# A change to a kernel

A Trainium2 kernel in raw Bass. Each change is traced through the code before it is run; then its result is given, and at the end why.

## The inputs

From the reference program:

~~~python
D_MODEL = 1024
BATCH = 1
SEQ = 256
DEPTH = 2
CHUNK = 64
HEAD_DIM = 64
ROT_DIM = HEAD_DIM // 4
ROPE_THETA = 500000.0
N_HEADS_A = 6
N_HEADS_B = 5
N_HEADS_C = 5
WIDTH_A = N_HEADS_A * HEAD_DIM
WIDTH_B = N_HEADS_B * HEAD_DIM
WIDTH_C = N_HEADS_C * HEAD_DIM
MIX_WIDTH = WIDTH_A + WIDTH_B + WIDTH_C
IDX_HEADS = 8
IDX_DIM = 64
TOPK_MAX = 256
PREV_CHUNKS = 8
BAND = (PREV_CHUNKS + 1) * CHUNK
REL_CLIP = 128
Q_BLOCK = 128
N_BRANCH = 3
FFN_HIDDEN = -(-8 * D_MODEL // (3 * 256)) * 256
RMS_EPS = 1e-6
FORGET_BIAS_LO = 2.0
FORGET_BIAS_HI = 6.0
SPLIT_SIZES = (WIDTH_A, WIDTH_A, WIDTH_A, IDX_HEADS * IDX_DIM, IDX_DIM, IDX_HEADS,
               3 * WIDTH_B, 3 * WIDTH_C, N_HEADS_C, N_BRANCH * D_MODEL)
IN_WIDTH = sum(SPLIT_SIZES)
N_MIXERS = 2
MOBA_HEADS = 16
MOBA_BLOCK = 256
MOBA_TOPK = 3
MOBA_Q_CHUNK = 32
DIL_GROUPS = ((128, 1), (512, 4), (2048, 16))
DIL_HEADS_PER_GROUP = 4
DIL_HEADS = DIL_HEADS_PER_GROUP * len(DIL_GROUPS)
DIL_BLOCK = 128
def setup_inputs(seed=0):
    out = dict(first_inputs(seed))
    for name, value in second_inputs(seed + 1).items():
        if name != "x":
            out[name + "_2"] = value
    return out
def setup_inputs(seed=0):
    import zlib
    import numpy as np
    out = dict(_drawn_inputs(seed))
    spreads = {}
    factors = {'ada_b': 3.32, 'norm1_g': 3.155}
    for name, (base, spread) in spreads.items():
        noise = np.random.default_rng([zlib.crc32(name.encode()), seed]).standard_normal(out[name].shape)
        drawn = base * np.exp(spread * noise) if base else spread * noise
        out[name] = __import__('jax').numpy.asarray(drawn.astype(out[name].dtype))
    for name, factor in factors.items():
        out[name] = (out[name] * factor).astype(out[name].dtype)
    return out
~~~

## The kernel

This version passes the check below. Parts that the changes do not touch are left out, as marked.

~~~python
from contextlib import ExitStack
import numpy as np
import concourse.bass as bass
from concourse import mybir
F32 = mybir.dt.float32
F32R = mybir.dt.float32r
I32 = mybir.dt.int32
ALU = mybir.AluOpType
ACT = mybir.ActivationFunctionType
AX_X = mybir.AxisListType.X
P = 128
S = 256
NT = S // P
# ... lines 14 to 19 left out
HA, HB, HC, HI = 6, 5, 5, 8
# ... lines 21 to 40 left out
FC = VC + HC * DH
GATE = FC + HC
# ... lines 43 to 75 left out
def constants():
# ... lines 77 to 85 left out
    parts.append(("tri", np.where(P + p <= np.arange(3 * P)[None, :], 1 / SCALE, 0.0)))
# ... lines 87 to 93 left out
    at, cols = {}, 0
    for name, a in parts:
        at[name] = (cols, cols + a.shape[1])
# ... lines 97 to 100 left out
        self.sem, self.name, self.known, self.new = sem, name, book[0], book[1]
        self.count = 0
    def mark(self, event):
        self.count += 1
        self.new[self.name, event] = self.count
        return 1
# ... lines 107 to 259 left out
        place = c["pair"] if c["kind"] == "gemm" else ("ada", c["bank"])
# ... lines 261 to 263 left out
def heads_one():
    out = [dict(kind="I", h=h, q=QI + h * DH, k=KI) for h in range(HI)]
    out += [dict(kind="B", h=h, q=QB + h * DH, k=KB + h * DH, v=VB + h * DH, o=(HA + h) * DH) for h in range(HB)]
    out += [dict(kind="C", h=h, q=QC + h * DH, k=KC + h * DH, v=VC + h * DH, o=(HA + HB + h) * DH) for h in range(HC)]
# ... lines 268 to 273 left out
def build(nc, dram, out, cat, book):
    with ExitStack() as ctx:
        program(nc, ctx, dram, out, cat, book)
def program(nc, ctx, dram, out, cat, book):
# ... lines 278 to 293 left out
        for n, i in enumerate(mine):
            i["home"], i["slot"], i["turn"] = home, n % size, n // size
            i["evicts"] = last_in.get(n % size)
            last_in[n % size] = i
    plan_at = [-(-nc.sbuf_base // 64) * 64]
    top = []
    def place(name, shape, dt=F32, at=None):
        size = int(np.prod(shape[1:])) * 4
        offset = plan_at[0] if at is None else at
        if at is None:
            plan_at[0] += -(-size // 32) * 32
        top.append(offset + size)
        t = nc.alloc_sbuf_tensor_at(name, list(shape), dt, offset=offset)
        return t, offset
    X, _ = place("x_rows", [P, NT, D])
    O, o_at = place("o_rows", [P, NT, D])
    HT, turned_at = place("turned", [P, KT, 2, S], F32R)
# ... lines 311 to 316 stand in the diff
    VEC, _ = place("row_vectors", [P, NV, CW])
    PROJ, union = place("proj_rows", [P, NT, PROJ_W])
    GATES, gates_at = place("gate_rows", [P, NT, 3 * D])
    ADA_G, _ = place("ada_units", [P, NG, UNIT_K, CW], at=gates_at)
    ADA_P, _ = place("ada_units_3", [P, NPR, UNIT_K, CW], at=union)
    assert NPR * UNIT_K * CW <= NT * PROJ_W
    AT, _ = place("turned_wide", [P, DFF // P, 2, S], F32R, at=union)
    TG, _ = place("ffn_tanh", [P, 2, NT, CW], at=union + FFN // P * 2 * S * 4)
    RT, _ = place("mlp_relu", [P, 2, NT, CW], at=union + DFF // P * 2 * S * 4)
    one_end = union + max(FFN // P * 2 * S * 4 + 2 * NT * CW * 4, NT * (PROJ_W + 3 * D) * 4)
    TGN = TG[:, :, :, :].rearrange("p a t (h s) -> p a (t h) s", s=S)
    RTN = RT[:, :, :, :].rearrange("p a t (h s) -> p (a t h) s", s=S)
    MOD, mod_at = place("mod_rows", [P, 6 * D], at=-(-one_end // 64) * 64)
    SUM_HI, _ = place("mod_rounded", [P, 6 * D], F32R, at=mod_at)
    ADA_U, _ = place("ada_units_4", [P, NU, UNIT_K, CW], at=mod_at + 6 * CW * 4)
    FIRST, _ = place("first_biases", [P, 4 * CW], at=turned_at + 4 * 2 * S * 4)
    free_at = [mod_at]
    def in_mod(name, shape):
        t, at = place(name, shape, at=free_at[0])
# ... lines 336 to 341 left out
    KEY2 = IDX[:, 0:NT * P].rearrange("p (t n) -> p t n", t=NT)
    QKV, _ = place("qkv_rows", [P, NT, 3 * D], at=union)
    RTMP, _ = place("rotary_tmp", [P, 2, CW], at=union + DFF // P * 2 * S * 4)
    QKV_END = union + NT * 3 * D * 4
    QKT2, _ = place("qk_turned_2", [P, 3, 2 * S], at=QKV_END)
    PT2, _ = place("probs_turned_2", [P, 6, 3 * P], at=QKV_END + 3 * 2 * S * 4)
    SM2, sm2_at = place("scores_2", [P, MOBA_H, 3 * P], at=QKV_END + 3 * 2 * S * 4 + 6 * 3 * P * 4)
    assert sm2_at + MOBA_H * 3 * P * 4 <= union + DFF // P * 2 * S * 4
    plan_at[0] = -(-max(top) // 64) * 64
    SM, _ = place("scores", [P, 3, 3 * P])
    PT, pt_at = place("probs_turned", [P, 2, 3 * P])
    MB, mb_at = place("bias_masks", [P, HB, S])
    CM, cm_at = place("forget_masks", [P, HC, 3 * P])
    WHOLE, _ = place("branch_turned", [P, 4, 2, S], F32R, at=o_at)
    MIXED, _ = place("mixed_turned", [P, 2, 2, S], F32R, at=mb_at)
    assert 4 * 2 * S * 4 <= NT * D * 4 and mb_at + 2 * 2 * S * 4 <= cm_at
    BT = [WHOLE[:, 0], WHOLE[:, 1], MIXED[:, 0], MIXED[:, 1], WHOLE[:, 2], WHOLE[:, 3]]
# ... lines 359 to 365 stand in the diff
    POS, _ = place("positions_int", [P, NT], I32)
    RB, _ = place("rel_rows", [DEPTH * HB, 2 * REL + 1], at=cm_at)
    RE, _ = place("rel_extended", [DEPTH * HB, 3 * P], at=cm_at + 2048)
    assert max(top) <= nc.sbuf_usable_end, (max(top), nc.sbuf_usable_end)
    scratch = nc.dram_tensor("rel_scratch", [DEPTH * HB, 3 * P], F32)
    def con(name):
        a, b = cat[name]
        return CON[:, a:b]
    used = [0]
    def small(n):
        used[0] += n
        assert used[0] <= 420
        return SMALL[:, used[0] - n:used[0]]
    COND, CT = small(KT), small(KT)
    POSF, ANG, KR, RED, COS, SIN = (small(NT), *(small(NT * 8) for _ in range(5)))
    MAX8 = small(16)
    FIRST_SHIFT, ZA, ZU, ZL, LF, F8 = (small(NT * HC) for _ in range(6))
# ... lines 383 to 388 left out
    BANK = [ctx.enter_context(nc.psum_tensor(f"bank{i}", [P, CW], F32)) for i in range(8)]
    SB_ = (4, 5)
    TQ, TP = 6, 7
    ZN, ZE, ZD = (BANK[TP][:, 3 * P + n * NT * HC:3 * P + (n + 1) * NT * HC] for n in range(3))
    ONE = dict(score=1, turn=3, weigh=3, qk=QKT, pt=PT, n_pt=2, n_qk=2, tp=(TP,) * (HI + HB + HC + HA - 2) + SB_)
    HALF = DIL_H // 2
# ... lines 395 to 401 left out
    def probs_banks(i, p):
        if (i, p) == (0, 2):
            return value_banks(i, 0)
        return SB_ if p % 2 else (TP, TQ)
# ... lines 406 to 409 left out
    def group_bank(s):
        return BANK[value_banks(1, 0)[0] if s else TP]
# ... lines 412 to 416 left out
    N_HEADS = HI + HB + HC + HA
# ... lines 418 to 457 left out
    forget = signal("forget")
# ... lines 459 to 496 left out
    def _(sp):
        sp.dma_start(COND, dram["c"].rearrange("b (p k) -> (b p) k", p=P)).then_inc(c_in, 16)
        sp.dma_start(CON[:, 0:n_early], dram["constants"][:, 0:n_early]).then_inc(const_in, 16)
        for item in stream:
            if item["kind"] == "vec":
# ... lines 502 to 508 left out
                sp.dma_start(VEC[:, n % NV, 0:ncols], row.to_broadcast([P, ncols])).then_inc(vec_in[n % NV], 16)
# ... lines 510 to 515 left out
            if item["kind"] == "ada":
# ... lines 517 to 521 left out
                if (l, c, i) == (0, 4, 0):
                    sp.dma_start(CON[:, n_early:n_const], dram["constants"][:, n_early:n_const]).then_inc(late_const_in, 16)
# ... lines 524 to 528 left out
            else:
# ... lines 530 to 538 left out
                if key == dil_at:
                    sp.wait_ge(masked.sem, masked.at((DEPTH - 1, HI + HB + HC - 1)))
                    a0, b0 = cat["dil0"][0], cat["dil2"][1]
                    sp.dma_start(DILM[:, :, :], dram["constants"][:, a0:b0].rearrange("p (g k) -> p g k", g=3)).then_inc(dil_in, 16)
# ... lines 543 to 551 left out
    def _(pool):
        first_gate = by_key["gate", 0, 0]["units"][0]["index"]
        pooled = [i for i in ada_ring if i["home"] == "mod"]
        def modulation_sum(u):
            pool.wait_ge(ada_in["mod"][0], 16 * (u["turn"] + 1))
            total = MOD[:, u["c"] * CW:(u["c"] + 1) * CW]
            for k in range(UNIT_K):
                kt = u["i"] * UNIT_K + k
                part = ada_raw(u)[:, k, :]
                ins = pool.tensor_scalar(part if kt else total, part, COND[:, kt:kt + 1], None, ALU.mult)
                if kt:
                    ins.then_inc(pool_chain.sem, pool_chain.mark(("scaled", u["c"], kt)))
                    pool.wait_ge(pool_chain.sem, pool_chain.at(("scaled", u["c"], kt)))
                    ins = pool.tensor_tensor(total, total, part, ALU.add)
# ... lines 566 to 570 left out
        def even_pair(i, p, factor):
            for h in (2 * p, 2 * p + 1):
                for m, cols in ((2 * h, slice(S, S + P)), (2 * h + 1, slice(0, S))):
# ... lines 574 to 579 left out
        for u in (i for i in ring if i["kind"] == "w"):
# ... lines 581 to 590 left out
            for b in range(n):
                pool.tensor_tensor(LO[:, s, b, 0:w], RAW[:, u["slot"], b, 0:w], HI_[:, s, b, 0:w].bitcast(F32),
                                   ALU.subtract).then_inc(lo_ready.sem, lo_ready.mark((u["index"], b)))
# ... lines 594 to 596 left out
    def _(pe):
# ... lines 598 to 620 left out
                pe.wait_ge(drained.sem, drained.at(c["before"]))
        def unit(c, i, A, tiles=range(NT), only=None, amid=None):
            u = c["units"][i]
            if i == 0 and tiles[0] == 0 and not only and c["before"] is not None:
# ... lines 625 to 628 left out
            for m, (a, b) in enumerate(nt):
# ... lines 630 to 633 left out
                for q, (part, W) in enumerate(((0, HI_), (1, HI_), (0, LO))):
                    if q == 2:
                        pe.wait_ge(lo_ready.sem, lo_ready.at((u["index"], b)))
                    for t in tiles:
                        ins = pe.matmul(BANK[2 * c["pair"] + t][:, 0:w], (A[a] if A is BT else A[:, a])[:, part, t * P:(t + 1) * P], W[:, s, b, 0:w],
# ... lines 639 to 658 left out
                pe.wait_ge(drained.sem, drained.at(c["before"]))
            elif i == 0:
                pair_free(c)
        def turned_unit(c, i, A):
# ... lines 663 to 667 left out
            for kt in range(KT):
# ... lines 669 to 671 left out
                if added_up:
                    for part in range(2):
                        pe.matmul(bank[:, 0:S], HI_[:, s, b, at:at + P], A[:, kt, part, :], start=kt == 0 and part == 0, stop=False)
# ... lines 675 to 697 left out
        def turn_tile(tag, src, n, ready):
# ... lines 699 to 703 left out
            for j in range(4):
                ins = pe.transpose(BANK[(TQ, TP)[n % 2]][:, j * P:(j + 1) * P],
                                   src[:, t, (4 * half + j) * P:(4 * half + j + 1) * P], con("ident"))
# ... lines 707 to 739 left out
        def turn(tag, src, groups, n, ready, ntiles=KT):
# ... lines 741 to 745 left out
            for t in range(NT):
                for j in range(min(2, ntiles - 2 * g)):
                    ins = pe.transpose(BANK[(TQ, TP)[n % 2]][:, (j * NT + t) * P:(j * NT + t + 1) * P],
                                       src[:, t, (2 * g + j) * P:(2 * g + j + 1) * P], con("ident"))
# ... lines 750 to 771 left out
        def attention(tag, heads, src, weave, pipe):
# ... lines 773 to 784 left out
            def turn_head(h):
                if real(h):
# ... lines 787 to 792 left out
                    for at, cols in ((0, slice(S, S + P)), (P, slice(0, P)), (2 * P, slice(P, S))):
                        ins = pe.transpose(bank[:, at:at + P], SM[:, h % N_SM, cols], con("ident"))
                    ins.then_inc(p_in_psum.sem, p_in_psum.mark((tag, h)))
            for k in range(len(heads) + pipe["weigh"]):
                h = k - pipe["score"]
                if 0 <= h < len(heads) and h % 2 == 0:
# ... lines 799 to 805 left out
                    for n in range(2):
                        rows_ = slice(n * DH, (n + 1) * DH)
                        pe.matmul(score_bank(h + n)[:, 0:S], pipe["qk"][rows_, slot, P:S], kk[rows_, :], start=True, stop=True)
                    for n in range(2):
                        rows_ = slice(n * DH, (n + 1) * DH)
                        pe.matmul(score_bank(h + n)[:, S:S + P], pipe["qk"][rows_, slot, 0:P], kk[rows_, 0:P], start=True, stop=True)\
                            .then_inc(scored.sem, scored.mark((tag, h + n)))
                if k < len(heads) and k % 2 == 0:
# ... lines 814 to 820 left out
                    for what, at in (("q", 0), ("k", S))[:2 if with_k else 1]:
                        for t in range(NT):
                            cols = KEY2[:, t, :] if one[what] == two[what] else src[:, t, one[what]:one[what] + 2 * DH]
                            ins = pe.transpose(BANK[TQ][:, at + t * P:at + (t + 1) * P], cols, con("ident"))
# ... lines 825 to 827 left out
        def last_attention(i):
# ... lines 829 to 837 left out
            def turn_pair(p):
# ... lines 839 to 843 left out
                for what, at in (("q", 0), ("k", S)):
                    for t in range(NT):
                        ins = pe.transpose(BANK[TQ][:, at + t * P:at + (t + 1) * P], QKV[:, t, one[what]:one[what] + 2 * DH], con("ident"))
                ins.then_inc(qk_in_psum.sem, qk_in_psum.mark((tag, p)))
            def score_pair(p):
# ... lines 849 to 851 left out
                for n in range(2):
                    rows_ = slice(n * DH, (n + 1) * DH)
                    pe.matmul(BANK[SB_[n]][:, 0:S], QKT2[rows_, p % 3, P:S], QKT2[rows_, p % 3, S:2 * S], start=True, stop=True)
                for n in range(2):
                    rows_ = slice(n * DH, (n + 1) * DH)
# ... lines 857 to 861 left out
            def turn_probs(p):
# ... lines 863 to 872 left out
                for n in range(2):
# ... lines 874 to 877 left out
                    for at, cols in ((0, slice(S, S + P)), (P, slice(0, P)), (2 * P, slice(P, S))):
                        ins = pe.transpose(bank[:, at:at + P], SM2[:, h, cols], con("ident"))
# ... lines 880 to 987 left out
        def keep_running(n):
            for _ in range(n):
                pe.matmul(BANK[3][:, :], con("ident"), ada_raw(scale0["units"][0])[:, 0, :], start=True, stop=True)
# ... lines 991 to 998 left out
        for l in range(DEPTH):
# ... lines 1000 to 1026 left out
            else:
                beginning(("n1", l), O, n1_rows, HT)
            gemms(HT, until=("proj",))
            heads = heads_one()
            def weave(k, amid, l=l):
                if 3 <= k < 3 + HC + 1:
                    forget_products(l, k - 3)
                if k < 4 * N_GATE:
                    unit(by_key["gate", l, k // 4], k % 4, HT, amid=amid)
                else:
                    c, u = (((0, "C"), 0), ((0, "C"), 1), ((1, "C"), 0))[k - 4 * N_GATE]
                    branch_unit(l, *c, u)
                    amid()
            def branch_unit(l, cc, b, u):
                pe.wait_ge(turned_lo.sem, turned_lo.at((("o", l), {"C": (3, 4), "B": (1, 2), "A": (N_PAIRS - 2, N_PAIRS - 1)}[b][u])))
                unit(by_key["branch", l, cc, b], u, HT if b == "A" else BT)
            def forget_products(l, c):
                if c == 0:
                    pe.wait_ge(rows.sem, rows.at(("logf", l)))
                    pe.wait_ge(late_const_in, 16)
                    lf = LF.rearrange("p (t h) -> p t h", t=NT)
                    pe.matmul(BANK[TP][:, 0:HC], con("tri")[:, P:2 * P], lf[:, 0, :], start=True, stop=True)
                    pe.matmul(BANK[TP][:, HC:2 * HC], con("tri")[:, S:3 * P], lf[:, 0, :], start=True, stop=False)
                    pe.matmul(BANK[TP][:, HC:2 * HC], con("tri")[:, P:S], lf[:, 1, :], start=False, stop=True)\
# ... lines 1051 to 1059 stand in the diff
            branch_unit(l, 1, "C", 1)
            for cc, b in ((0, "B"), (0, "A"), (1, "B")):
                for u in range(2):
                    branch_unit(l, cc, b, u)
            ready = lambda g: (drained, ("branch", l, g // 2, "A"))
            Y = GATES[:, :, 2 * D:3 * D]
            turn(("y", l), Y, range(4), 0, ready)
            branch_unit(l, 1, "A", 0)
            turn(("y", l), Y, range(4), 1, ready)
            branch_unit(l, 1, "A", 1)
            turn_and_start(("y", l), Y, ready, AT, turned_before=2)
            sums()
            ending(AT, (("n2", l), O, n2_rows))
            beginning(("n2", l), O, n2_rows, HT)
            c = todo.pop(0)
            assert c["key"] == ("ffu", l, 0)
            for i in range(len(c["units"])):
                unit(c, i, HT)
            sums()
            first_turn = lambda l=l: turn_ffn(pe, turned, turned_lo, rows, drained, ("a", l), 0, CW // P, BANK, TQ, TP, O, con)
# ... lines 1080 to 1083 left out
        for i in range(2):
# ... lines 1085 to 1089 left out
            first_turn = lambda i=i: turn_ffn(pe, turned, turned_lo, rows, drained, ("a2", i), 0, CW // P, BANK, TQ, TP, O, con)
# ... lines 1091 to 1120 left out
    def _(act):
# ... lines 1122 to 1133 left out
        def bring_exp_table():
            act.activation(NMR[:, 0:1], con("eps")[:, 0:1], ACT.Exp)
        def prep_chunk(key, ahead=NH):
            prep(last_unit[key] + 1 + ahead)
        def turn_hi(tag, A, ntiles=KT, order=None, part=slice(None)):
            for m, g in list(enumerate(order or range(-(-ntiles // 2))))[part]:
                n = min(2, ntiles - 2 * g)
                act.wait_ge(turned.sem, turned.at((tag, g)))
                act.activation(A[:, 2 * g:2 * g + n, 0, :], BANK[(TQ, TP)[m % 2]][:, 0:n * S].rearrange("p (k s) -> p k s", k=n),
                               ACT.Copy).then_inc(turned_hi.sem, turned_hi.mark((tag, g)))
        def first_hi(half):
# ... lines 1145 to 1147 left out
            for k in (2 * g, 2 * g + 1):
                part = BANK[TP][:, k % 2 * S:(k % 2 + 1) * S]
                ins = act.activation(part, part, ACT.Identity, scale=GAINED[:, k:k + 1], bias=SHIFT[:, k:k + 1])
            ins.then_inc(act_side.sem, act_side.mark(("whole", half)))
            for g, (signal_, event) in ((2 * half, (rows, ("whole", half))), (2 * half + 1, (act_side, ("whole", half)))):
                act.wait_ge(signal_.sem, signal_.at(event))
                act.activation(HT[:, 2 * g:2 * g + 2, 0, :], BANK[(TQ, TP)[g % 2]][:, :].rearrange("p (k s) -> p k s", k=2), ACT.Copy)\
                    .then_inc(turned_hi.sem, turned_hi.mark((("n1", 0), g)))
        def unit_rows(half):
            act.wait_ge(rows.sem, rows.at("inverse root"))
            cols = slice(half * CW, (half + 1) * CW)
# ... lines 1159 to 1161 left out
        def turn_hi_ffn(tag, j, n):
            for t in range(NT):
                act.wait_ge(turned.sem, turned.at((tag, j, t)))
                act.activation(AT[:, 4 * j:4 * j + n, 0, t * P:(t + 1) * P], BANK[(TQ, TP)[t]][:, 0:n * P].rearrange("p (k s) -> p k s", k=n),
# ... lines 1166 to 1169 left out
        def turn_hi_tile(tag, A, n):
            t, half = n // 2, n % 2
            act.wait_ge(turned.sem, turned.at((tag, "tile", n)))
            act.activation(A[:, 4 * half:4 * half + 4, 0, t * P:(t + 1) * P],
                           BANK[(TQ, TP)[n % 2]][:, :].rearrange("p (k s) -> p k s", k=4), ACT.Copy)\
# ... lines 1175 to 1188 left out
        def bring_root_table(tag):
            act.activation(NMR[:, 0:1], con("eps")[:, 0:1], ACT.Sqrt).then_inc(act_chain.sem, act_chain.mark(("table", tag)))
        def root(tag, dst, src, eps, scale):
            act.wait_ge(rows.sem, rows.at(("var", tag)))
            act.activation(dst, src, ACT.Sqrt, scale=scale, bias=con("eps")[:, eps:eps + 1])\
                .then_inc(act_side.sem, act_side.mark(("root", tag)))
        def across_norm(key, tag, rms, next_tag):
# ... lines 1196 to 1198 left out
            if rms:
                act.wait_ge(act_side.sem, act_side.at(("squares", tag, 0)))
                for t in range(NT):
                    ins = act.activation(STAT[:, 4 + t:5 + t], STAT[:, t:t + 1], ACT.Identity, scale=1.0 / D, bias=con("eps")[:, 0:1])
# ... lines 1203 to 1217 left out
        def pair_hi(l, h):
            p = (h - HI) // 2
            act.wait_ge(headed.sem, headed.at((l, h)))
            for part, lo, hi in pair_parts(p):
                ins = act.activation(part[lo:hi, 0, :], BANK[ONE["tp"][h - 1]][lo:hi, 0:S], ACT.Copy)
            ins.then_inc(turned_hi.sem, turned_hi.mark((("o", l), p)))
        def even_probs(tag, h):
            act.wait_ge(rows.sem, rows.at(("inverse sums", tag, h)))
            for m, cols in ((2 * h, slice(S, S + P)), (2 * h + 1, slice(0, S))):
# ... lines 1227 to 1264 left out
        def last_attention(i):
# ... lines 1266 to 1272 left out
            def exps(p):
                for h in (2 * p, 2 * p + 1):
                    act.wait_ge(masked.sem, masked.at((tag, h)))
                    for m, cols in ((2 * h, slice(S, S + P)), (2 * h + 1, slice(0, S))):
                        ins = act.activation(SM2[:, h, cols], SM2[:, h, cols], ACT.Exp, bias=NM[:, m:m + 1], scale=-1.0, accum_out=RS[:, m:m + 1])
                    ins.then_inc(exped.sem, exped.mark((tag, h)))
            def group_exp(s):
                act.wait_ge(rows.sem, rows.at(("group_max", s)))
                part = group_bank(s)[:, 0:HALF * NT]
                act.activation(part, part, ACT.Exp, scale=-1.0).then_inc(act_side.sem, act_side.mark(("group_exp", s)))
            def evens(p):
                act.wait_ge(rows.sem, rows.at(("weighted", p // 3) if i else ("inverse sums", tag, p)))
                for h in (2 * p, 2 * p + 1):
                    act.wait_ge(exped.sem, exped.at((tag, h)))
                    for m, cols in ((2 * h, slice(S, S + P)), (2 * h + 1, slice(0, S))):
# ... lines 1288 to 1381 left out
        act.activation(RSTD, STAT[:, 0:NT], ACT.Sqrt, scale=1.0 / D, bias=con("eps")[:, 0:1])\
# ... lines 1383 to 1386 left out
        for l in range(DEPTH):
# ... lines 1388 to 1397 left out
            for j in range(N_PROJ):
                prep_chunk(("proj", l, j))
                if j == 3:
# ... lines 1401 to 1404 left out
                    act.activation(KEY2.rearrange("p t (two d) -> p t two d", two=2),
                                   PROJ[:, :, KI:KI + DH].unsqueeze(2).to_broadcast([P, NT, 2, DH]), ACT.Copy)\
# ... lines 1407 to 1418 left out
            def weave(k, l=l):
# ... lines 1420 to 1422 left out
                if k == 2:
                    act.wait_ge(rows.sem, rows.at(("zu", l)))
                    act.activation(ZL, ZU, ACT.Ln).then_inc(act_side.sem, act_side.mark(("zl", l)))
                if k == 4:
                    for h in range(HB):
                        act.wait_ge(bias_in[h], 16 * (l + 1))
                    act.activation(MB[0:CHUNK, :, 0:CHUNK], con("band")[0:CHUNK, S - CHUNK:S].unsqueeze(1).to_broadcast([CHUNK, HB, CHUNK]), ACT.Copy)\
# ... lines 1430 to 1436 left out
            turn_hi(("y", l), AT, part=slice(0, 1))
            prep_chunk(("branch", l, 1, "B"))
            turn_hi(("y", l), AT, part=slice(1, 2))
            prep_chunk(("branch", l, 1, "A"))
            turn_hi(("y", l), AT, part=slice(2, 3))
            prep_chunk(("branch", l, 1, "A"), NH + 1)
            turn_hi(("y", l), AT, part=slice(3, 4))
# ... lines 1444 to 1453 left out
            for n in range(CW // P, FFN // P):
# ... lines 1455 to 1457 left out
                gate, up = (tile_product(act, ("fft", l, n), 0), pair_banks(("fft", l, n))[1]) if l == 0 else (BANK[TQ], BANK[TP])
# ... lines 1459 to 1470 left out
        for i in range(2):
# ... lines 1472 to 1479 left out
            for n in range(CW // P, DFF // P, 2):
# ... lines 1481 to 1483 left out
                for m in (n, n + 1):
                    act.wait_ge(rows.sem, rows.at(("sum", i, m)))
                    act.activation(RTN[:, m % 4, :], BANK[(TQ, TP)[m % 2]][:, 0:S], ACT.Relu).then_inc(act_side.sem, act_side.mark(("relu tile", i, m)))
                    prep_chunk(("mit", i, n), NH - 1 if m == n else NH)
                    hidden_hi(("a2", i), m, BANK[(TQ, TP)[m % 2]][:, 0:S])
# ... lines 1489 to 1491 left out
    def _(dve):
        v = nc.vector
        step = [0]
        def link(ins):
            step[0] += 1
            ins.then_inc(chain.sem, chain.mark(step[0]))
            dve.wait_ge(chain.sem, step[0])
# ... lines 1499 to 1501 left out
        def say(ins, event):
            tell(ins, rows, event)
# ... lines 1504 to 1517 left out
        def ada_upto(n):
            while ada_done[0] < len(ada_units) and ada_units[ada_done[0]][0] < n:
# ... lines 1520 to 1524 left out
                cols = slice(u["c"] * CW, (u["c"] + 1) * CW)
# ... lines 1526 to 1543 left out
                if u["i"] == KT // UNIT_K - 1 and in_two(u["l"], u["c"]):
# ... lines 1545 to 1549 left out
                    ins = v.tensor_tensor(SUM_LO[:, low_slot[u["l"], u["c"]], :], partial, SUM_HI[:, cols].bitcast(F32), ALU.subtract)
                tell(ins, ada_used, u["index"])
        def ada_drain(key):
            _, l, c = key
            cols = slice(c * CW, (c + 1) * CW)
# ... lines 1555 to 1576 left out
        def turn_lo(tag, A, ntiles=KT, order=None, part=slice(None)):
            for m, g in list(enumerate(order or range(-(-ntiles // 2))))[part]:
                n = min(2, ntiles - 2 * g)
                dve.wait_ge(turned_hi.sem, turned_hi.at((tag, g)))
                tell(v.tensor_tensor(A[:, 2 * g:2 * g + n, 1, :], BANK[(TQ, TP)[m % 2]][:, 0:n * S].rearrange("p (k s) -> p k s", k=n),
                                A[:, 2 * g:2 * g + n, 0, :].bitcast(F32), ALU.subtract),
                    turned_lo, (tag, g))
        def turn_lo_ffn(tag, j, n):
            for t in range(NT):
                dve.wait_ge(turned_hi.sem, turned_hi.at((tag, j, t)))
                tell(v.tensor_tensor(AT[:, 4 * j:4 * j + n, 1, t * P:(t + 1) * P], BANK[(TQ, TP)[t]][:, 0:n * P].rearrange("p (k s) -> p k s", k=n),
                                AT[:, 4 * j:4 * j + n, 0, t * P:(t + 1) * P].bitcast(F32), ALU.subtract),
                    turned_lo, (tag, j, t))
        def hidden_lo(tag, n, h):
            dve.wait_ge(turned_hi.sem, turned_hi.at((tag, "hidden", n)))
            tell(v.tensor_tensor(AT[:, n, 1, :], h, AT[:, n, 0, :].bitcast(F32), ALU.subtract), turned_lo, (tag, "tile", n))
        def both_parts(to, bank):
            return v.tensor_reduce(to, bank[:, :].rearrange("p (two s) -> p s two", two=2), AX_X, ALU.add)
        def turn_lo_tile(tag, A, n):
            t, half = n // 2, n % 2
            dve.wait_ge(turned_hi.sem, turned_hi.at((tag, "tile", n)))
            part = A[:, 4 * half:4 * half + 4, :, t * P:(t + 1) * P]
            tell(v.tensor_tensor(part[:, :, 1, :], BANK[(TQ, TP)[n % 2]][:, :].rearrange("p (k s) -> p k s", k=4),
                                 part[:, :, 0, :].bitcast(F32), ALU.subtract), turned_lo, (tag, "tile", n))
        def first_columns(half):
            columns, cols = BANK[SB_[1]], slice(4 * half, 4 * half + 4)
# ... lines 1603 to 1605 left out
            say(v.scalar_tensor_tensor(GAINED[:, cols], columns[:, KT + 4 * half:KT + 4 * half + 4], 1.0, GAIN[:, cols], ALU.add, ALU.mult),
# ... lines 1607 to 1609 left out
            for k in (2 * g, 2 * g + 1):
                part = BANK[TQ][:, k % 2 * S:(k % 2 + 1) * S]
                ins = v.tensor_scalar(part, part, GAINED[:, k:k + 1], SHIFT[:, k:k + 1], ALU.mult, ALU.add)
            say(ins, ("whole", half))
            turn_lo(("n1", 0), HT, part=slice(2 * half, 2 * half + 2))
# ... lines 1615 to 1631 left out
        def across_rms(key, gain, factor, tag, coef, shift, next_tag):
            def take(t, step):
# ... lines 1634 to 1638 left out
                say(v.tensor_tensor(bank if coef is None else xs, xs, bank, ALU.add), ("x", key, t))
            def norm(t):
# ... lines 1641 to 1648 left out
                for half, bank in ((0, first), (1, second)):
                    cols = slice(half * CW, (half + 1) * CW)
                    if coef is not None:
                        say(v.scalar_tensor_tensor(O[:, t, cols], bank[:, :], RR[:, t:t + 1],
# ... lines 1653 to 1659 left out
                    else:
                        say(ins, ("h", tag, t, half))
# ... lines 1662 to 1664 left out
        def attention(tag, heads, mask_of, weave, pipe, outputs, late):
# ... lines 1666 to 1672 left out
            for k in range(len(heads) + pipe["weigh"]):
                h = k - pipe["score"] - 1
                if real(h):
                    dve.wait_ge(exped.sem, exped.at((tag, h)))
                    say(v.reciprocal(RR[:, 2 * h:2 * h + 2], RS[:, 2 * h:2 * h + 2]), ("inverse sums", tag, h))
                weave(k)
                h = k - pipe["score"]
                if 0 <= h < len(heads):
                    hd = heads[h]
                    if hd["kind"] == "I":
                        dve.wait_ge(act_side.sem, act_side.at(("keys", tag)))
                        dve.wait_ge(exped.sem, exped.at((tag, h)))
                        for t, cols in ((1, slice(0, S)), (0, slice(S, S + P))):
                            acc = IDX[:, cols]
                            if h == 0:
                                prev = con("band")[:, 0:S] if t else con("band")[:, P:S]
# ... lines 1689 to 1704 left out
        say(v.memset(FIRST[:, 2 * CW:4 * CW], 0.0), "cleared")
# ... lines 1706 to 1708 left out
        say(v.tensor_scalar(COND, COND, 0.5, None, ALU.mult), "cond")
        dve.wait_ge(const_in, 16)
        say(v.tensor_scalar(ONES_R[:, :], con("ident"), 0.0, 1.0, ALU.mult, ALU.add), "ones")
        def tables():
            dve.wait_ge(rel_in, 16)
            link(v.tensor_scalar(RE[:, 0:S], RB[:, 1:S + 1], 1 / SCALE, None, ALU.mult))
            say(v.tensor_scalar(RE[:, S:3 * P], RB[:, 2 * REL:2 * REL + 1].to_broadcast([DEPTH * HB, P]), 1 / SCALE, None, ALU.mult), "rel")
        def angles():
# ... lines 1717 to 1719 left out
            for t in range(NT):
                link(v.tensor_scalar(ANG[:, 8 * t:8 * t + 8], con("inv"), POSF[:, t:t + 1], None, ALU.mult))
# ... lines 1722 to 1732 left out
            say(v.tensor_scalar(SIN, RED, pi_in, -pi_in, ALU.min, ALU.max), "sin")
            link(v.tensor_scalar(KR, RED, float(np.pi / 2), -float(two_pi), ALU.is_gt, ALU.mult))
            link(v.scalar_tensor_tensor(RED, RED, float(np.pi / 2), KR, ALU.add, ALU.add))
            say(v.tensor_scalar(COS, RED, pi_in, -pi_in, ALU.min, ALU.max), "cos")
# ... lines 1737 to 1740 left out
        say(v.reciprocal(RR[:, 0:NT], RSTD), "inverse root")
        sums_upto(8)
        for l in range(DEPTH):
# ... lines 1744 to 1751 left out
            def tables_to_psum():
                v.tensor_copy(BANK[TP][:, 0:NT * 8], COS)
                link(v.tensor_copy(BANK[TP][:, NT * 8:2 * NT * 8], SIN))
            def rope(col, n, l, event=None):
                for t in range(NT):
                    hv = PROJ[:, t, col:col + n * DH].rearrange("p (h d) -> p h d", d=DH)
                    x1, x2 = hv[:, :, 0:8], hv[:, :, 8:16]
                    cs, sn = (BANK[TP][:, at + 8 * t:at + 8 * t + 8].unsqueeze(1).to_broadcast([P, n, 8]) for at in (0, NT * 8))
                    a, c = (BANK[TP][:, at:at + 8 * n].rearrange("p (h d) -> p h d", d=8) for at in (P, 2 * P))
# ... lines 1761 to 1765 left out
                    v.tensor_tensor(x1, a, b, ALU.subtract)
                    ins = v.tensor_tensor(x2, c, d, ALU.add)
                    if t == NT - 1 and event:
                        say(ins, event)
                    else:
                        link(ins)
            for j in range(N_PROJ):
                key = ("proj", l, j)
                if j < N_PROJ - 1:
                    before(key)
                b = vec_ready(dve, ("b_in", l, j))
                banks = product_ready(dve, key)
                for t in range(NT):
                    for at, to, m in proj_pieces(j):
                        ins = v.tensor_tensor(PROJ[:, t, to:to + m], banks[t][:, at:at + m], b[:, at:at + m], ALU.add)
                tell(ins, drained, key)
                if j == 0:
                    if l == 0:
                        dve.wait_ge(act_side.sem, act_side.at("cos"))
                    tables_to_psum()
                if j == 1:
                    rope(QA, 2 * HA, l)
                if j == 3:
# ... lines 1789 to 1794 stand in the diff
            say(v.tensor_tensor(as2(ZA), as2(ZN), z, ALU.min), ("nabs", l))
            def log_forget(step, l=l):
                if step == 0:
                    dve.wait_ge(act_side.sem, act_side.at(("ze", l)))
                    say(v.tensor_scalar(ZU, ZE, 1.0, None, ALU.add), ("zu", l))
                    link(v.scalar_tensor_tensor(ZD, ZU, -1.0, ZE, ALU.add, ALU.subtract))
                    link(v.reciprocal(ZA, ZU))
                    link(v.tensor_tensor(ZD, ZD, ZA, ALU.mult))
# ... lines 1803 to 1809 stand in the diff
                if hd["kind"] == "C":
                    return CM[:, hd["h"], 0:S], CM[:, hd["h"], S:S + P]
                return IDX[:, 0:S], IDX[:, S:S + P]
            first = by_key[("gate", l, 0)]["units"][0]["index"]
            def pair_lo(h, l=l):
                p = (h - HI) // 2
                dve.wait_ge(turned_hi.sem, turned_hi.at((("o", l), p)))
                for part, lo, hi in pair_parts(p):
                    ins = v.tensor_tensor(part[lo:hi, 1, :], BANK[ONE["tp"][h - 1]][lo:hi, 0:S], part[lo:hi, 0, :].bitcast(F32), ALU.subtract)
                tell(ins, turned_lo, (("o", l), p))
            def weave(k, l=l):
                if k == N_HEADS + ONE["turn"] - 1:
                    branch_out(0, "C")
                if k in (1, 2):
                    log_forget(k - 1)
                if k == 3:
                    dve.wait_ge(forget.sem, forget.at((l, "cols")))
                    say(v.tensor_copy(F8, BANK[TP][:, 0:2 * HC]), ("forget cols", l))
                elif 4 <= k < 4 + HC:
                    c = k - 4
                    dve.wait_ge(forget.sem, forget.at((l, c)))
                    v.scalar_tensor_tensor(CM[:, c, 0:S], BANK[TP][:, 0:S], F8[:, HC + c:HC + c + 1], con("causal"), ALU.subtract, ALU.add)
                    say(v.scalar_tensor_tensor(CM[:, c, S:S + P], BANK[TP][:, 0:P], F8[:, c:c + 1], con("causal")[:, P:S], ALU.subtract, ALU.add),
                        ("forget mask", l, c))
                if k == HI:
                    dve.wait_ge(act_side.sem, act_side.at(("bias mask", l)))
            def late(k, pair_out, l=l):
# ... lines 1837 to 1852 left out
                if 0 <= r < TOPK // 8:
                    for a, cols in ((0, slice(0, S)), (8, slice(S, S + P))):
                        ins = v.max(MAX8[:, a:a + 8], IDX[:, cols])
                    link(ins)
                    for a, cols in ((0, slice(0, S)), (8, slice(S, S + P))):
# ... lines 1858 to 1881 left out
            turn_lo(("y", l), AT, part=slice(0, 2))
            branch_out(1, "A")
            turn_lo(("y", l), AT, part=slice(2, 4))
# ... lines 1885 to 1916 left out
            for n in range(CW // P, FFN // P):
                key = ("fft", l, n)
                g, u = (bank[:, 0:S] for bank in (pair_banks(key) if l == 0 else (BANK[TQ], BANK[TP])))
# ... lines 1920 to 1922 left out
                if l:
                    say(both_parts(g, tile_product(dve, key, 0)), ("gate tile", l, n))
# ... lines 1925 to 1934 left out
                say(v.scalar_tensor_tensor(u, tg, 0.5, u, ALU.mult, ALU.mult), (("a", l), "hidden", n))
                after(key)
            hidden_lo(("a", l), FFN // P - 1, pair_banks(("fft", l, FFN // P - 1))[1][:, 0:S] if l == 0 else BANK[TP][:, 0:S])
# ... lines 1938 to 1951 left out
        def across_ln(key, tag, names, next_tag):
# ... lines 1953 to 1959 left out
            def norm(t):
                say(v.bn_aggr(MV[:, 2 * t:2 * t + 2], STAT[:, 12 * t:12 * t + 12]), ("var", (tag, t)))
                for half in range(2):
# ... lines 1963 to 1965 left out
                    ins = v.scalar_tensor_tensor(bank, bank, MV[:, 2 * t:2 * t + 1], g, ALU.subtract, ALU.mult)
# ... lines 1967 to 1976 left out
                    else:
                        say(ins, ("h", tag, 0, half))
            across_norm(take, norm, next_tag)
        def last_attention(i):
            tag, heads = ("two", i), heads_two(i)
            nh = len(heads)
            def project(j):
# ... lines 1984 to 1987 left out
                for t in range(NT):
                    if rot:
                        r = rot // DH
                        four = lambda a: a.rearrange("p (h two d) -> p h two d", two=2, d=DH // 2)
                        wide = lambda name: con(name).rearrange("p (two d) -> p two d", two=2).unsqueeze(1).to_broadcast([P, r, 2, DH // 2])
# ... lines 1993 to 2003 left out
            def mask_pair(p):
                for h in (2 * p, 2 * p + 1):
                    dve.wait_ge(scored.sem, scored.at((tag, h)))
                    mask = DILM[:, heads[h]["h"] // 4, :] if i else con("causal")
# ... lines 2008 to 2011 left out
            def inverse_sums(p):
                dve.wait_ge(exped.sem, exped.at((tag, 2 * p + 1)))
                say(v.reciprocal(RR[:, 4 * p:4 * p + 4], RS[:, 4 * p:4 * p + 4]), ("inverse sums", tag, p))
# ... lines 2015 to 2022 left out
            def out_lo(p):
                kt = out_tile(heads[2 * p])
                dve.wait_ge(turned_hi.sem, turned_hi.at((("o2", i), p)))
                tell(v.tensor_tensor(HT[:, kt, 1, :], weighed_bank(i, p)[:, 0:S], HT[:, kt, 0, :].bitcast(F32), ALU.subtract),
                     turned_lo, (("o2", i), p))
            by_group = lambda a: a.rearrange("p (g c) -> p g c", g=3)
            for_groups = lambda a: a.unsqueeze(1).to_broadcast([P, 3, 2 * NT])
            def group_least(s):
# ... lines 2031 to 2033 left out
                say(v.tensor_tensor(by_group(ww), by_group(mx), for_groups(gm), ALU.subtract), ("group_max", s))
            def group_weights(s):
# ... lines 2036 to 2044 left out
                say(v.tensor_tensor(by_group(to), by_group(ww), for_groups(total), ALU.mult), ("weighted", s))
# ... lines 2046 to 2099 left out
        for i in range(2):
# ... lines 2101 to 2106 left out
            say(ins, ("a2", i, 0))
            for n in range(CW // P, DFF // P, 2):
                key = ("mit", i, n)
                for m in (n, n + 1):
                    h = BANK[(TQ, TP)[m % 2]][:, 0:S]
                    if m == CW // P:
                        turn_lo_ffn(("a2", i), 0, CW // P)
                    say(both_parts(h, tile_product(dve, key, m - n)), ("sum", i, m))
                    if m > CW // P:
                        hidden_lo(("a2", i), m - 1, BANK[(TQ, TP)[(m - 1) % 2]][:, 0:S])
                    dve.wait_ge(act_side.sem, act_side.at(("relu tile", i, m)))
                    say(v.tensor_tensor(h, RTN[:, m % 4, :], h, ALU.mult), (("a2", i), "hidden", m))
            hidden_lo(("a2", i), DFF // P - 1, BANK[TP][:, 0:S])
            residual(("mo", i, 0))
            across_ln(("mo", i, 1), ("end2", i), ("ln_mlp_g", "ln_mlp_b", i), ("x", 1) if i == 0 else None)
def turn_ffn(pe, turned, turned_lo, rows, drained, tag, j, n, BANK, TQ, TP, O, con):
    signal_, event = (drained, ("ffu", tag[1], j)) if tag[0] == "a" else (rows, (*tag, j))
    pe.wait_ge(signal_.sem, signal_.at(event))
    for t in range(NT):
        if j:
            pe.wait_ge(turned_lo.sem, turned_lo.at((tag, j - 1, t)))
        for k in range(n):
            ins = pe.transpose(BANK[(TQ, TP)[t]][:, k * P:(k + 1) * P],
                               O[:, t, (j % 2) * CW + k * P:(j % 2) * CW + (k + 1) * P], con("ident"))
        ins.then_inc(turned.sem, turned.mark((tag, j, t)))
def unit_index(key):
    chunks, _ = plan()
# ... lines 2134 to 2138 left out
def traced(nc, arrays, cat, book):
# ... lines 2140 to 2144 left out
    build(nc, dram, out, cat, book)
# ... lines 2146 to 2148 left out
    for name, to in (("w_ffn_in", "w_ffn_tiles"), ("mlp_w_in_2", "mlp_w_tiles_2")):
# ... lines 2150 to 2153 left out
def kernel(**inputs):
    import concourse.bacc as bacc
    from concourse.bass_utils import run_bass_kernel_spmd
    const, cat = constants()
# ... lines 2158 to 2161 left out
    traced(bacc.Bacc("TRN2", target_bir_lowering=False, num_devices=1, dynamic_dma_scratch_size=1024), arrays, cat, ({}, values))
    nc = traced(bacc.Bacc("TRN2", target_bir_lowering=False, num_devices=1, dynamic_dma_scratch_size=1024), arrays, cat, (values, {}))
    return run_bass_kernel_spmd(nc, [arrays], core_ids=[0]).results[0]["out_0_dram"]
~~~

## The check

Each version is built for the chip and then run in the instruction-level simulator with its race detector on. The run must end, and the outputs must be finite and agree with the reference within bounds. A version can fail by a data race, a semaphore race, a deadlock, NaN or inf, wrong values, a read of memory that it has not written, or a refusal by the build. The simulator fills memory that was never written with NaN and refuses most reads of bytes that still belong to an earlier tile.

## Change 1, to the kernel above

~~~diff
--- before.py
+++ after.py
@@ -311,6 +311,7 @@
     SUM_LO, _ = place("sum_low", [P, 2, CW], F32R)
     ONES_R, _ = place("ones_rounded", [P, P], F32R)
     ONES = ONES_R[:, :].bitcast(F32)
+    LFR, _ = place("forget_rounded", [P, 2, NT * HC], F32R)
     RAW, _ = place("raw_units", [P, NR, UNIT_K, CW])
     HI_, _ = place("hi_units", [P, NH, UNIT_K, CW], F32R)
     LO, _ = place("lo_units", [P, NH, UNIT_K, CW], F32R)
@@ -359,7 +360,9 @@
     ADA_M, _ = place("ada_units_2", [P, NC, UNIT_K, CW], at=pt_at)
     assert pt_at + NC * UNIT_K * CW * 4 <= cm_at + HC * 3 * P * 4
     n_early, n_const = cat["inv"][1], cat["dil0"][0]
-    CON, _ = place("constants", [P, n_const])
+    CON, con_at = place("constants", [P, n_const])
+    CON_R, _ = place("constants_rounded", [P, n_const], F32R, at=con_at)
+    TRI_R = CON_R[:, cat["tri"][0] + P:cat["tri"][1]]
     DILM, _ = place("dilated_masks", [P, 3, S], at=cm_at)
     SMALL, _ = place("small", [P, 420])
     SQ = SM[:, :, :].rearrange("p a b -> p (a b)")[:, 0:NT * CW].rearrange("p (t n) -> p t n", t=NT)
@@ -1051,9 +1054,11 @@
                         .then_inc(forget.sem, forget.mark((l, "cols")))
                     return
                 pe.wait_ge(rows.sem, rows.at(("forget cols", l) if c == 1 else ("forget mask", l, c - 2)))
-                pe.matmul(BANK[TP][:, 0:S], LF[:, c - 1:c].to_broadcast([P, P]), con("tri")[:, P:3 * P], start=True, stop=False)
-                pe.matmul(BANK[TP][:, 0:S], LF[:, HC + c - 1:HC + c].to_broadcast([P, P]), con("tri")[:, 0:S], start=False, stop=True)\
-                    .then_inc(forget.sem, forget.mark((l, c - 1)))
+                for t, cols, onto in ((0, slice(0, S), slice(0, S)), (1, slice(0, P), slice(P, S))):
+                    for part in range(2):
+                        ins = pe.matmul(BANK[TP][:, onto], LFR[:, part, t * HC + c - 1:t * HC + c].to_broadcast([P, P]), TRI_R[:, cols],
+                                        start=(t, part) == (0, 0), stop=(t, part) == (1, 1))
+                ins.then_inc(forget.sem, forget.mark((l, c - 1)))
             attention(l, heads, PROJ, weave, ONE)
             while todo[0]["key"][0] in ("gate", "branch"):
                 todo.pop(0)
@@ -1789,6 +1794,8 @@
                     rope(QI, HI + 1, l, ("keys", l))
                 after(key)
             dve.wait_ge(late_const_in, 16)
+            if l == 0:
+                v.tensor_copy(TRI_R, con("tri")[:, P:3 * P])
             z = PROJ[:, :, FC:FC + HC]
             as2 = lambda a: a.rearrange("p (t h) -> p t h", t=NT)
             link(v.tensor_scalar(as2(ZN), z, -1.0, None, ALU.mult))
@@ -1803,7 +1810,10 @@
                 else:
                     dve.wait_ge(act_side.sem, act_side.at(("zl", l)))
                     link(v.tensor_tensor(ZL, ZL, ZD, ALU.subtract))
-                    say(v.scalar_tensor_tensor(LF, ZN, 0.0, ZL, ALU.max, ALU.add), ("logf", l))
+                    link(v.scalar_tensor_tensor(ZN, ZN, 0.0, ZL, ALU.max, ALU.add))
+                    v.tensor_copy(LF, ZN)
+                    link(v.tensor_copy(LFR[:, 0, :], ZN))
+                    say(v.tensor_tensor(LFR[:, 1, :], ZN, LFR[:, 0, :].bitcast(F32), ALU.subtract), ("logf", l))
             def mask_of(hd, l=l):
                 if hd["kind"] == "B":
                     return MB[:, hd["h"], ::-1], MB[:, hd["h"], 0:P][:, ::-1]
~~~

### Trace

1. Hunks in order.
 - Hunk 1 places `LFR`, [P, 2, NT*HC] F32R: 2·10·4 = 80 bytes, padded to 96 per partition. Buffers placed after it move up.
 - Hunk 2 adds `CON_R`, an F32R tensor on the bytes of `CON`, and `TRI_R`, columns P:3P of "tri" (256 wide).
 - Hunk 3 replaces two fp32 matmuls per head into `BANK[TP]` with four F32R ones. `forget` is still marked once.
 - Hunk 4 adds a Vector copy `con("tri")[:, P:3 * P]` → `TRI_R`, in layer 0 only.
 - Hunk 5 puts log-forget into `ZN` (bank TP, columns 384:394), then into `LF`, `LFR[:, 0]` and `LFR[:, 1]`, with "logf" on the last.

2. Space and placement. Growth is 96 bytes before later bases are rounded. NR, NH, NC, NV and the `in_mod` sizes stand in left-out lines, so no total can be formed. 96 is a multiple of 32, and later bases such as `mod_at` are rounded to 64. The printed overlay asserts compare differences between placements, and both sides move together. `CON_R` has an explicit `at`, so it takes no bytes and does not advance `plan_at`.

3. Is the triangle slice the right one? "tri" holds 1/SCALE where P + p <= j, for j in 0..383. Column x of `TRI_R` is j = 128 + x, so it is nonzero where p <= x.
 - Old first matmul: tile 0 against columns 128:384 onto 0:256. New t=0: `TRI_R[:, 0:256]` onto 0:256, which is identical.
 - Old second matmul: tile 1 against columns 0:256. Its columns 0:128 are zero for every p, because P + p > j. Columns 128:256 went onto 128:256.
 - New t=1: `TRI_R[:, 0:128]` onto 128:256. This gives the same sum without the zero half.

4. Run the four matmuls for c=1, the first head. Stationary column is `t * HC + c - 1`: 0 for t=0 and 5 for t=1. The old code used c-1 = 0 and HC+c-1 = 5. At c=3 they are 2 and 7; at c=5 they are 4 and 9, the last of the ten columns. `weave` covers k=3..8, so c=0..5 and no index runs over.

5. PSUM flags. (0,0) has start=True and writes columns 0:256, setting their bits. (0,1) adds over 0:256. (1,0) and (1,1) add over 128:256, whose bits are set. The last has stop=True on only half of the columns. Could 0:128 be left unfinished? The Trainium skill's PSUM page states that `last_mm` behaves as 0x0 and has no observable effect, so the data there is complete. The increment sits on `ins`, the last of the four; matmuls complete in program order, so it covers them all.

6. Operand legality. Both operands of each new matmul are F32R and the output is a fp32 PSUM bank of 256 or 128 columns. The stationary operand is a step-0 broadcast of one column, [P, P], the pattern the fp32 form also had. The skill does not say whether F32R with step 0 is special; nothing printed forbids it. `TRI_R` is produced by a Vector instruction whose output dtype is F32R, and both `LFR` parts likewise, so the rounded operands do not come raw from DMA under that name.

7. Who writes `TRI_R` before PE reads it? `dve.wait_ge(late_const_in, 16)` stands directly ahead of the copy. PE waits for this same semaphore before using "tri", which places it in the late DMA. The copy has no increment of its own. The next Vector instruction, `link(v.tensor_scalar(as2(ZN), ...))`, increments `chain` and waits, and "logf" comes much later on the same strict FIFO queue. PE's c=0 waits for "logf" before its first read of `con("tri")`, so neither the fp32 name nor the F32R name is read during the rewrite. Layer 1 does no copy; the late constants are loaded once, and the bytes persist.

8. Does the in-place copy damage fp32 readers? Source and destination are exactly the same bytes, element for element. The hazard described for two-port modes concerns shifted, partial overlap: here each element is written only where it was read. Values are 0 and 1/SCALE. With head width 64 the natural scale is 1/8, giving 8.0, exact after rounding; the SCALE line itself is left out.

9. The new Vector chain. `link` completes the `ZL` subtraction. Then `ZN = max(ZN, 0) + ZL` has one PSUM input and one SBUF input, fp32 output to PSUM, and is linked. `v.tensor_copy(LF, ZN)` and the linked `LFR[:, 0, :]` copy only read `ZN` and write different bytes. The subtract then takes `ZN` from PSUM and `LFR[:, 0]` from SBUF after the link's wait. Does anything see `LF` unfinished? It is followed by a waited Vector instruction before "logf", so PE's c=0 read is ordered.

10. Bank TP during those instructions. `ZN` is at columns 384:394, `ZE` to 404, `ZD` to 414, with no overlap. "ze" was awaited at step 0 and Scalar's `Ln` on `ZU` to `ZL` runs in SBUF, before "zl". PE's first TP use in this phase is c=0, behind "logf"; index heads produce scores in `SB_` and query/key transposes go to `TQ`. The first start in TP therefore comes after the last `ZN` read. `ZN` is next rewritten in layer 1, after the projection.

11. Reuse. At c=1 PE waits ("forget cols", 0), given after "logf", so both `LFR` parts have landed. At c=2 it waits ("forget mask", l, 0), so the bank has been read by both mask instructions. Layer 1 writes `LFR` after Vector waited for `forget` (0, 4) at k=8 of layer 0, which the last matmul marks. That closes write-after-read.

12. Precision. A rounded high part plus a rounded remainder carries almost the whole fp32 value, and the triangle is exact. The row sums and the fp32 column sums `F8` may differ by a few units near fp32 rounding, small against mask values of this kind. The index selection does not use them.

13. Weighing. No ordering fault or indexing fault was found. The riskiest access is the in-place F32R rewrite of "tri", closed by the wait on `late_const_in` before it and PE's wait on "logf" after it. What remains is the added space and an unstated builder rule on a broadcast F32R stationary operand. The forecast is that this version passes.

Verdict before the run: it passes the check (chance of passing: 83 in 100).

### Result

The version read memory that it had not written, or went out of bounds.

~~~text
RuntimeError: Attempt to read data for sbuf tensor constants_85 (id: 42) accessed memory that's potentially conflicting with
  - constants_rounded_86 (line 306, 
~~~

## Trying a fix

The message refuses a read under `constants_85`, id 42, because its bytes conflict with `constants_rounded_86`; the text after "line 306" is cut. Hunk 2 puts both names on one address, and hunk 4 rewrites columns P:3P of "tri" through `TRI_R`. From then on those bytes belong to the rounded tensor. After "logf", the `c == 0` branch of `forget_products` still reads `con("tri")[:, P:2 * P]`, `[:, S:3 * P]` and `[:, P:S]` through `CON`. The order is sound, but the name is stale, and layer 1 repeats the reads. All three need the rounded owner viewed as fp32: columns 0:P, P:S and 0:P of `TRI_R`. This keeps the fp32 products and takes no space, unlike a separate 1024-byte triangle. The copy's own source read precedes its write.

~~~diff
--- before.py
+++ after.py
@@ -1049,7 +1049,7 @@
                     pe.wait_ge(late_const_in, 16)
                     lf = LF.rearrange("p (t h) -> p t h", t=NT)
-                    pe.matmul(BANK[TP][:, 0:HC], con("tri")[:, P:2 * P], lf[:, 0, :], start=True, stop=True)
-                    pe.matmul(BANK[TP][:, HC:2 * HC], con("tri")[:, S:3 * P], lf[:, 0, :], start=True, stop=False)
-                    pe.matmul(BANK[TP][:, HC:2 * HC], con("tri")[:, P:S], lf[:, 1, :], start=False, stop=True)\
+                    pe.matmul(BANK[TP][:, 0:HC], TRI_R[:, 0:P].bitcast(F32), lf[:, 0, :], start=True, stop=True)
+                    pe.matmul(BANK[TP][:, HC:2 * HC], TRI_R[:, P:S].bitcast(F32), lf[:, 0, :], start=True, stop=False)
+                    pe.matmul(BANK[TP][:, HC:2 * HC], TRI_R[:, 0:P].bitcast(F32), lf[:, 1, :], start=False, stop=True)\
                         .then_inc(forget.sem, forget.mark((l, "cols")))
                     return
~~~

All printed reads of "tri" after the copy now use its last writer's tensor, with the same addresses and fp32 values, and "logf" still orders the copy before them. No bytes or semaphores are added. `SUM_HI` and `LFR` already use fp32 bitcasts in the same way. Remaining risks are a left-out reader of "tri", an ownership check coarser than the rewritten columns, and a hidden rule on broadcast F32R operands; together they are modest. Chance of passing: 85 in 100.

The patched version passed the check.

The run confirms that the three matmuls may read the rewritten columns as an fp32 view of `TRI_R`. The same bytes are read in the same order as before, so the patch only quiets the check; the patched version was not run on a chip. It gives up no part of the change and no overlap. No other printed read of "tri" after the copy needs mending; left-out lines were not shown.

## Why change 1 failed

The deciding rule comes from the message and the check's wording: bytes are read through the tensor that wrote them last. In the kernel before the change, no printed line wrote over the "tri" columns under another name, so reads through `con("tri")` matched their owner.

On a chip these reads would fetch the same bytes in both versions, ordered by the wait on "logf". Only the checker objects.

The trace in hindsight. Step 7 had the place and dropped it: "PE's c=0 waits for "logf" before its first read of `con("tri")`, so neither the fp32 name nor the F32R name is read during the rewrite." It asked about reads during the copy and not about reads after it. Step 8 then asked whether the copy damages fp32 readers and answered by element-for-element overlap and by values (0 and 1/SCALE), assuming that intact bytes may be read under either name.

The printed code and the check's wording were enough to raise the question. `place` makes a separate tensor by `nc.alloc_sbuf_tensor_at` for each name, and the printed lines of the c == 0 branch keep the old one. The same code reads rounded tensors as fp32 by `.bitcast(F32)` on the owner, as in `ONES_R[:, :].bitcast(F32)`. Step 13 repeated the error by taking the wait on "logf" as closing the access.

The slice, column, flag and ordering counts of steps 3, 4, 5 and 11 hold on recount, and the patched version keeps those four F32R matmuls.

To carry over. When a change writes bytes of a tensor through a second tensor laid on them, list every read of those bytes under the old name that comes before the old name writes them again. In this simulator most such reads are refused even if they are ordered and the values are intact; a bitcast of the tensor that wrote them is accepted.
